# A change to a kernel

A Trainium2 kernel in raw Bass. Each change is traced through the code before it is run; then its result is given, and at the end why.

## The inputs

From the reference program:

~~~python
D_MODEL = 1024
BATCH = 1
SEQ = 128
DEPTH = 1
DEC_BATCH = 1
DEC_SEQ = 256
PAST_LEN = 128
GRID_W = 64
D_SSM = 512
SSM_GROUP = 16
N_SSM_GROUPS = D_SSM // SSM_GROUP
SSM_STATE = 64
N_DIR = 2
D_GMLP = D_MODEL - D_SSM
GMLP_HEADS = 4
GMLP_HEAD_DIM = D_GMLP // GMLP_HEADS
CHUNK = 128
D_MIX = D_SSM + D_GMLP
D_IN = D_SSM + 2 * D_GMLP
N_EXPERTS = 16
N_EXPERT_GROUPS = 4
EXPERTS_PER_GROUP = N_EXPERTS // N_EXPERT_GROUPS
TOP_K = 2
D_EXPERT = 512
N_MOD = 6
EPS = 1e-6
DT_MIN = 1e-3
DT_MAX = 1e-1
kernel_name = "hybrid_s5_gmlp_grouped_moe_diffusion_step"
~~~

The reference program's inputs, by name, type and shape:

~~~text
x_prompt: float32 [1, 128, 1024]
x_sample: float32 [1, 256, 1024]
c: float32 [1, 1024]
state_ssm_re: float32 [1, 1, 2, 32, 64]
state_ssm_im: float32 [1, 1, 2, 32, 64]
c_ctx: float32 [1024]
norm1_w: float32 [1, 1024]
norm2_w: float32 [1, 1024]
w_mod: float32 [1, 1024, 6144]
b_mod: float32 [1, 6144]
w_in: float32 [1, 1024, 1536]
ssm_a_re: float32 [1, 2, 32, 64]
ssm_a_im: float32 [1, 2, 32, 64]
ssm_log_dt: float32 [1, 2, 32]
ssm_b_re: float32 [1, 2, 32, 64, 16]
ssm_b_im: float32 [1, 2, 32, 64, 16]
ssm_c_re: float32 [1, 2, 32, 16, 64]
ssm_c_im: float32 [1, 2, 32, 16, 64]
ssm_d: float32 [1, 512]
w_glu: float32 [1, 512, 512]
gmlp_ln_w: float32 [1, 512]
gmlp_ln_b: float32 [1, 512]
gmlp_w_s: float32 [1, 4, 128, 128]
gmlp_b_s: float32 [1, 4, 128]
w_out: float32 [1, 1024, 1024]
router_w: float32 [1024, 16]
router_b: float32 [16]
w_gate: float32 [1, 16, 1024, 512]
w_up: float32 [1, 16, 1024, 512]
w_down: float32 [1, 16, 512, 1024]
final_norm_w: float32 [1024]
~~~

## The kernel

This version passes the check below. Parts that the changes do not touch are left out, as marked.

~~~python
from contextlib import ExitStack
import concourse.bass as bass
from concourse import mybir
F32 = mybir.dt.float32
I32 = mybir.dt.int32
U32 = mybir.dt.uint32
ALU = mybir.AluOpType
ACT = mybir.ActivationFunctionType
AX = mybir.AxisListType
P = 128
D = 1024
KD = D // P
DS = 512
NT = 3
CH = 4
NC = 97
TOK = NC * CH
T0 = [0, 132, 260]
GP = 16
Q = 2 * GP
ROWS = 98
LAT = 33
HEADS = 4
NE = 16
DE = 512
PAIRS = 2 * NT * P
SORTED = PAIRS + P
UNIT = 4096
EPS = 1e-6
PI = 3.141592653589793
BIG = 1.0e30
class Steps:
    def __init__(self, eng, sem):
        self.eng, self.sem, self.n = eng, sem, 0
    def __call__(self, ins):
        ins.then_inc(self.sem, 1)
        self.n += 1
        return self.n
    def settle(self, n=None):
        self.eng.wait_ge(self.sem, self.n if n is None else n)
def build(nc, io):
    ctx = ExitStack()
    with ctx:
        sems = {}
        def S(name):
            if name not in sems:
                sems[name] = ctx.enter_context(nc.semaphore(name))
            return sems[name]
        arena = ctx.enter_context(nc.sbuf_tensor("arena", [P, 9 * UNIT + 16128], F32))
        n_i = ctx.enter_context(nc.sbuf_tensor("n_i", [P, NE], I32))
        off_i = ctx.enter_context(nc.sbuf_tensor("off_i", [P, NE], I32))
        pos_u = ctx.enter_context(nc.sbuf_tensor("pos_u", [P, 8], U32))
        wts = ctx.enter_context(nc.sbuf_tensor("wts", [P, 8], F32))
        psum = ctx.enter_context(nc.psum_tensor("psum", [P, 8, 512], F32))
        bank = [psum[:, i, :] for i in range(8)]
        def view(off, *dims):
            n = 1
            for x in dims:
                n *= x
            v = arena[:, off:off + n]
            if len(dims) == 2:
                v = v.rearrange("p (a b) -> p a b", a=dims[0])
            if len(dims) == 3:
                v = v.rearrange("p (a b c) -> p a b c", a=dims[0], b=dims[1])
            if len(dims) == 4:
                v = v.rearrange("p (a b c d) -> p a b c d", a=dims[0], b=dims[1], c=dims[2])
            return v
        def slot(s):
            return s * UNIT
        F = 9 * UNIT
        X = view(F, NT, D)
        h1T = view(F + 3072, KD, TOK)
        yT = h1T
        U = view(F + 6176, GP, NC)
        L = view(F + 7728, GP, P)
# ... lines 76 to 80 left out
        BT = view(slot(7), 2, Q, 16)
        Bb = view(slot(7) + 1024, 2, Q, 16)
        Cbd = view(slot(8) + 2048, 2, Q, 32)
        CA = view(slot(3), 2, Q, P)
        BB = [view(slot(5), Q, P), view(slot(2), Q, P)]
        rawB = arena[0:64, slot(6):slot(6) + 2048]
        rawC = arena[0:64, F + 7728:F + 7728 + 2048]
        CT = view(F + 9776, 2, Q, 16)
        prod1 = view(F + 10800, Q, 16)
        prod2 = view(F + 11312, Q, 16)
        Bt = view(slot(7), 2, Q, P)
        V = view(slot(5), 2 * ROWS, 32)
        prm = slot(6) + 2176
        lnw = view(prm, DS)
        lnb = view(prm + 512, DS)
        bsr = view(prm + 1024, HEADS, P)
        wsraw = view(slot(2), HEADS, P)
        wsT = view(slot(2) + 512, HEADS, P)
        wout = [view(slot(7), KD, 512), view(slot(8), KD, 512)]
        g1rows = view(F + 6176, 2, D)
        abrows = view(F + 9776, 2, 2, D)
        modrows = arena[0:96, F + 8736:F + 8864]
        g2rows = view(F + 10240, 2, D)
        h2 = view(slot(6), NT, D)
        h2T = view(F + 3072, KD, NT * P)
        hsr = view(slot(7), 6, D)
        hTs = view(F + 3072, KD, SORTED)
        ystage = view(F + 12288, D)
        actT = view(F + 13312, 4, P)
        sg = view(F + 13824, 2, P)
        picked = view(slot(3), NT, 2, D)
        fnw = view(slot(5), D)
        cur = [F + 14928]
        def small(*dims):
            n = 1
            for x in dims:
                n *= x
            v = view(cur[0], *dims)
            cur[0] += n
            assert cur[0] <= F + 16128
            return v
        ident = small(P)
        vecT = small(P)
        sil = small(KD, 2)
        modT = small(6, 2, KD)
        aff1 = small(2, KD)
        Tre = small(2, 2, GP)
        Tim = small(2, 2, GP)
        dt1, dt2 = small(2, 2, GP), small(2, 2, GP)
        pt1, pt2 = small(2, 2, GP), small(2, 2, GP)
        st = small(32)
        fin = small(2, Q)
        epsc = small(1)
        bnst, bnag = small(6), small(6)
        pc = [prm]
        def temp(*dims):
            n = 1
            for x in dims:
                n *= x
            v = view(pc[0], *dims)
            pc[0] += n
            assert pc[0] <= slot(7)
            return v
# ... lines 144 to 157 left out
        hsd = nc.dram_tensor("sorted_tokens", (SORTED, D), F32, kind="Internal").ap()
        modd = nc.dram_tensor("modulation_rows", (6, 2, D), F32, kind="Internal").ap()
        ysd = nc.dram_tensor("sorted_outputs", (SORTED, D), F32, kind="Internal").ap()
# ... lines 161 to 165 left out
        wd = io["w_down"][0].rearrange("e (k p) n -> p e k n", p=P)
        def mod_half(m, h):
            return ("mod", 2 * m + h, w_mod[:, :, m * D + h * 512:m * D + h * 512 + 512])
        def in_part(n):
            return ("in", n, w_in[:, :, n * 512:n * 512 + 512])
        units = [mod_half(0, 0), mod_half(0, 1), mod_half(1, 0), mod_half(1, 1), in_part(0), in_part(1), in_part(2)] \
            + [mod_half(m, h) for m in range(2, 6) for h in range(2)]
        RING = 2
        GROUPS = 3
        EROUNDS = NE // GROUPS
        def chunk_dst(t, b):
            return U[32 * t:32 * t + 32, b:GP:4, :]
        def chunk_src(t, b):
            return psum[32 * b:32 * b + 32, 0:4, 0:TOK].rearrange("p c (j t) -> p t c j", t=CH)[:, t, :, :]
        def eunits(g):
            return view(slot(3 * g), KD, 512), view(slot(3 * g + 1), KD, 512), view(slot(3 * g + 2), 4, D)
        router_w = view(slot(6) + 3840, KD, NE)
        rbrow = view(slot(6) + 3968, NE)
        rc = [slot(6) + 3072]
        def rtemp(*dims):
            n = 1
            for x in dims:
                n *= x
            v = view(rc[0], *dims)
            rc[0] += n
            assert rc[0] <= slot(6) + 3840
            return v
# ... lines 193 to 201 left out
        FAM = "abc"
        block = ctx.enter_context(nc.Block())
        @block.sync
        def _(sp):
            def prologue_unit(i):
                if i >= RING:
                    sp.wait_ge(S("unit_used"), i - RING + 1)
                sp.dma_start(view(slot(i % RING), KD, 512), units[i][2]).then_inc(S(f"unit_in{i % RING}"), 16)
            sp.wait_ge(S("vec_in"), 5 * 16)
            prologue_unit(0)
# ... lines 212 to 223 left out
            sp.dma_start(wglu, io["w_glu"][0].rearrange("(k p) n -> p k n", p=P)).then_inc(S("wglu_in"), 16)
            sp.dma_start(lnw, io["gmlp_ln_w"][0].partition_broadcast(P)).then_inc(S("ln_in"), 16)
            sp.dma_start(lnb, io["gmlp_ln_b"][0].partition_broadcast(P)).then_inc(S("ln_in"), 16)
            sp.dma_start(bsr, io["gmlp_b_s"][0].partition_broadcast(P)).then_inc(S("ln_in"), 16)
            sp.wait_ge(S("bt_ready"), 16)
            sp.dma_start(wsraw, io["gmlp_w_s"][0].rearrange("h p q -> p h q")).then_inc(S("ws_in"), 16)
# ... lines 230 to 236 left out
            def load(g, e):
                for name, dst, w in zip(("gate", "up", "down"), eunits(g), (wg, wu, wd)):
                    if not isinstance(e, int) or e >= GROUPS:
                        for f in FAM:
                            if name == "gate":
                                sp.wait_ge(S(f"act_done_{f}"), (e - (GROUPS - 1)) * 4)
                            if name == "down":
                                sp.wait_ge(S(f"evac_v_{f}"), (e - (GROUPS - 1)) + 1)
                    src = w[:, e, :, :] if isinstance(e, int) else \
                        w[:, bass.ds(e, 1), :, :].rearrange("p o k n -> p (o k) n")
                    sp.dma_start(dst, src).then_inc(S(f"{name}_in{g}"), 16)
            sp.wait_ge(S("mod_rows_out"), 1)
            sp.dma_start(modd.rearrange("m s (k p) -> (m s k) p", p=P), modrows).then_inc(S("modd_in"), 16)
            sp.wait_ge(S("modd_in"), 16)
            sp.wait_ge(S("y_ready"), 4)
            sp.dma_start(g1rows.rearrange("p a b -> p (a b)"),
                         modd[2].rearrange("s d -> (s d)").partition_broadcast(P)).then_inc(S("g1_in"), 16)
            sp.wait_ge(S("states_copied"), 1)
            load(1, 1)
            sp.wait_ge(S("yt_done"), 4)
            for i, m in enumerate((4, 3)):
                sp.dma_start(abrows[:, i].rearrange("p a b -> p (a b)"),
                             modd[m].rearrange("s d -> (s d)").partition_broadcast(P)).then_inc(S("ab_in"), 16)
            sp.wait_ge(S("unit_used"), 15)
            load(0, 0)
            for t in range(6):
                if t == 0:
                    sp.wait_ge(S("tok_sent"), 16 * 7)
                sp.dma_start(hsr[:, t, :], hsd[t * P:(t + 1) * P, :]).then_inc(S(f"hs_in{t}"), 16)
            sp.wait_ge(S("hs_ready"), 12)
            sp.dma_start(g2rows.rearrange("p a b -> p (a b)"),
                         modd[5].rearrange("s d -> (s d)").partition_broadcast(P)).then_inc(S("g2_in"), 16)
            sp.wait_ge(S("routed"), 1)
            load(2, 2)
            with sp.Fori(1, EROUNDS) as r:
                for g in range(GROUPS):
                    load(g, r * GROUPS + g)
            load(0, NE - 1)
            for f in FAM:
                sp.wait_ge(S(f"evac_v_{f}"), NE - 2 + 1)
            sp.dma_start(fnw, io["final_norm_w"].partition_broadcast(P)).then_inc(S("fnw_in"), 16)
            sp.wait_ge(S("states_copied"), 1)
            for ri, name in enumerate(("out_re", "out_im")):
# ... lines 280 to 287 left out
        def _(pe):
            mm, tr = nc.tensor.matmul, nc.tensor.transpose
            pe.wait_ge(S("ident_ready"), 1)
            pe.wait_ge(S("vec_in"), 5 * 16)
            pe.wait_ge(S("d_in"), 4 * 16)
            tr(bank[7][:, 0:96], vrows[0:96, :], ident[0:96, 0:96]).then_inc(S("vec_ready"), 1)
            pe.wait_ge(S("a_in"), 4 * 16)
            tr(bank[6][:, 0:P], arow[:, :], ident[:, :])
            pe.wait_ge(S("adt_done"), 1)
            tr(bank[6][:, P:P + 64], adrow[0:64, :], ident[0:64, 0:64]).then_inc(S("acol_ready"), 1)
            def unit_wait(i):
                pe.wait_ge(S(f"unit_in{i % RING}"), 16 * (i // RING + 1))
                return view(slot(i % RING), KD, 512)
            def modulation(i, b):
                w = unit_wait(i)
                m, half = divmod(units[i][1], 2)
                for kk in range(4):
                    o = bank[b][:, 16 * m:16 * m + 16].rearrange("p (s k) -> p k s", s=2)[:, 4 * half + kk, :]
                    for k in range(KD):
                        last = mm(o, w[:, k, kk * P:(kk + 1) * P], sil[:, k, :], start=(k == 0), stop=(k == KD - 1))
                return last
            pe.wait_ge(S("sil_ready"), 1)
            for i in range(2):
                modulation(i, 5).then_inc(S("unit_used"), 1)
            pe.wait_ge(S("b_in"), 32)
            for h in range(16):
                last = tr(bank[h // 8][:, (h % 8) * 64:(h % 8) * 64 + 64],
                          rawB.rearrange("q (n h) -> q h n", h=16)[:, h, :], ident[0:64, 0:64])
            last.then_inc(S("bt_raw_ready"), 1)
            modulation(2, 5).then_inc(S("unit_used"), 1)
            pe.wait_ge(S("c_in"), 64)
            for h in range(16):
                last = tr(bank[2 + h // 8][:, (h % 8) * 64:(h % 8) * 64 + 64],
                          rawC[:, h * P:(h + 1) * P], ident[0:64, 0:64])
            last.then_inc(S("ct_raw_ready"), 1)
            modulation(3, 5).then_inc(S("unit_used"), 1)
            pe.wait_ge(S("xn_done"), 3)
            for k in range(KD):
                if k == 1:
                    pe.wait_ge(S("mod_a_copied"), 1)
                if k >= 2:
                    pe.wait_ge(S("h1_done"), k - 1)
                for t in range(NT):
                    last = tr(bank[4 + k % 2][:, T0[t]:T0[t] + P], xn[:, t, k * P:(k + 1) * P], ident[:, :])
                last.then_inc(S("xt_ready"), 1)
            def z_columns(w, c, out):
                for k in range(KD):
                    last = mm(out, w[:, k, c * P:(c + 1) * P], h1T[:, k, :], start=(k == 0), stop=(k == KD - 1))
                return last
            pe.wait_ge(S("h1_done"), KD)
            pe.wait_ge(S("gap_done"), 1)
            w = unit_wait(4)
            for c in range(4):
                pe.wait_ge(S("raw_copied"), 2)
                last = z_columns(w, c, bank[c][:, 0:TOK])
            last.then_inc(S("unit_used"), 1)
            pe.wait_ge(S("bb_done"), 1)
            pe.wait_ge(S("small_copied"), 2)
            for q in range(Q):
                out = bank[6 + q // 16][:, (q % 16) * 32:(q % 16) * 32 + 32]
# ... lines 348 to 360 left out
            for n in range(16):
                if n >= 4:
                    pe.wait_ge(S("v_copied"), n - 3)
                for ri in range(2):
                    for j in range(2):
# ... lines 366 to 370 left out
            for c in range(4):
                if c >= 2:
                    pe.wait_ge(S("ug_done"), c - 1)
                last = z_columns(w, c, bank[4 + c % 2][:, 0:TOK])
                last.then_inc(S("zu_ready") if c < 3 else S("unit_used"), 1)
            w = unit_wait(6)
            pe.wait_ge(S("lk_copied"), 1)
            for t in range(NT):
                b = (7, 4, 5)[t]
                if t > 0:
                    pe.wait_ge(S("ug_done"), t + 2)
                for k in range(KD):
                    last = mm(bank[b][:, :], h1T[:, k, T0[t]:T0[t] + P], w[:, k, :],
                              start=(k == 0), stop=(k == KD - 1))
                last.then_inc(S("zv_ready") if t < 2 else S("unit_used"), 1)
            pe.wait_ge(S("ws_in"), 16)
            pe.wait_ge(S("vg_done"), 2)
            for h in range(HEADS):
                last = tr(bank[4][:, h * P:(h + 1) * P], wsraw[:, h, :], ident[:, :])
            last.then_inc(S("ws_ready"), 1)
            pe.wait_ge(S("ws_copied"), 1)
            pe.wait_ge(S("vg_done"), 3)
            for t in range(NT):
                pe.wait_ge(S("vn_done"), t + 1)
                b = (7, 5, 6)[t]
                for h in range(HEADS):
                    last = mm(bank[b][:, h * P:(h + 1) * P], vn[:, t, h * P:(h + 1) * P], wsT[:, h, :],
                              start=True, stop=True)
                last.then_inc(S("spatial_ready"), 1)
            pe.wait_ge(S("lat_states"), 1)
            pe.wait_ge(S("ctx_states"), 1)
            pe.wait_ge(S("v_copied"), 16)
            for b in range(4):
                for c in range(4):
                    gp = 4 * c + b
                    out = bank[b][:, c * NC:(c + 1) * NC]
                    mm(out, L[:, gp, :], U[:, gp, :], start=True, stop=False)
                    for d in range(2):
                        for ri in range(2):
                            last = mm(out, CA[:, ri, d * GP + gp, :],
                                      V[:, d * ROWS + d:d * ROWS + d + NC, ri * GP + gp],
                                      start=False, stop=(d == 1 and ri == 1))
                last.then_inc(S("y_ready"), 1)
            pe.wait_ge(S("fin_done"), 1)
            tr(bank[4][0:64, 0:P], fin.rearrange("p a b -> p (a b)"), ident[:, :]).then_inc(S("states_ready"), 1)
            pe.wait_ge(S("yg_done"), 3)
            for i in range(7, 11):
                modulation(i, 5).then_inc(S("unit_used"), 1)
            pe.wait_ge(S("wglu_in"), 16)
            pe.wait_ge(S("g_done"), 16)
            for c in range(4):
                for k in range(4):
                    last = mm(bank[c][:, 0:TOK], wglu[:, k, c * P:(c + 1) * P], gT[:, k, :],
                              start=(k == 0), stop=(k == 3))
                last.then_inc(S("glu_ready"), 1)
            for i in range(11, 15):
                modulation(i, 5).then_inc(S("unit_used"), 1)
            pe.wait_ge(S("mod_b_done"), 1)
            tr(bank[7][0:96, 0:P], modT.rearrange("p m s k -> p (m s k)"), ident[:, :]).then_inc(S("mod_rows_ready"), 1)
            pe.wait_ge(S("yt_done"), 4)
            pe.wait_ge(S("wout_in"), 32)
            for n in range(6):
                if n == 0:
                    pe.wait_ge(S("yg_done"), 3)
                    pe.wait_ge(S("states_copied"), 1)
                    pe.wait_ge(S("mod_rows_out"), 1)
                if n >= 4:
                    pe.wait_ge(S("x1_done"), n - 3)
                t, h = divmod(n, 2)
                for k in range(KD):
                    last = mm(bank[4 + n % 4][:, :], yT[:, k, T0[t]:T0[t] + P], wout[h][:, k, :],
                              start=(k == 0), stop=(k == KD - 1))
                last.then_inc(S("wo_ready"), 1)
            for n in range(6):
                t, h = divmod(n, 2)
                pe.wait_ge(S("h2_done"), t + 1)
                if n >= 4:
                    pe.wait_ge(S("h2t_copied"), n - 3)
                for kk in range(4):
                    k = 4 * h + kk
                    last = tr(bank[n % 4][:, kk * P:(kk + 1) * P], h2[:, t, k * P:(k + 1) * P], ident[:, :])
# ... lines 452 to 482 left out
            def one_pass(f, e, g, width, start):
                wgt, wup, wdn = eunits(g)
                for j in range(4):
                    for c, w in ((0, wgt), (P, wup)):
                        for k in range(KD):
                            last = mm(bank[j][:, c:c + width], w[:, k, j * P:(j + 1) * P],
                                      hTs[:, k, bass.ds(start, width)], start=(k == 0), stop=(k == KD - 1))
                    last.then_inc(S(f"gu_ready_{f}"), 1)
            def down(f, e, g, width):
                wdn = eunits(g)[2]
                for h in range(2):
                    for j in range(4):
                        last = mm(bank[4 + h][0:width, :], actT[:, j, 0:width], wdn[:, j, h * 512:h * 512 + 512],
                                  start=(j == 0), stop=(j == 3))
                    last.then_inc(S(f"down_ready_{f}"), 1)
# ... lines 498 to 531 left out
        def _(act):
            A = nc.scalar.activation
# ... lines 534 to 545 left out
            act.wait_ge(S("phase_done"), 1)
            A(tp[5][:, :], adcol[:, 0, :], ACT.Exp).then_inc(S("trig_done"), 1)
            A(sincos_out, sincos_in, ACT.Sin).then_inc(S("trig_done"), 1)
            act.wait_ge(S("small_copied"), 1)
            A(sil.rearrange("p k s -> p s k"), vecT[:, 0:16].rearrange("p (s k) -> p s k", s=2),
              ACT.Silu).then_inc(S("sil_ready"), 1)
            act.wait_ge(S("x_in"), 48)
            for t in range(NT):
                n = a(A(xn[:, t, :], X[:, t, :], ACT.Square, accum_out=st[:, t:t + 1]))
            a.settle()
            A(st[:, 3:6], st[:, 0:3], ACT.Sqrt, bias=epsc[:, 0:1], scale=1.0 / D).then_inc(S("root_done"), 1)
            act.wait_ge(S("rstd_done"), 1)
            for t in range(NT):
                A(xn[:, t, :], X[:, t, :], ACT.Copy, scale=st[:, 6 + t:7 + t]).then_inc(S("xn_done"), 1)
            act.wait_ge(S("aff1_done"), 1)
            for k in range(KD):
                act.wait_ge(S("xt_ready"), k + 1)
                b = bank[4 + k % 2]
                A(h1T[:, k, 0:P], b[:, 0:P], ACT.Identity, bias=modT[:, 0, 0, k:k + 1], scale=aff1[:, 0, k:k + 1])
                A(h1T[:, k, T0[1]:TOK], b[:, T0[1]:TOK], ACT.Identity, bias=modT[:, 0, 1, k:k + 1],
                  scale=aff1[:, 1, k:k + 1]).then_inc(S("h1_done"), 1)
            act.wait_ge(S("unit_used"), 5)
            for b in range(2):
                for t in range(CH):
                    last = A(chunk_dst(t, b), chunk_src(t, b), ACT.Copy)
            last.then_inc(S("u_done_a"), 1)
            act.wait_ge(S("lk_ready"), 1)
# ... lines 573 to 579 left out
            for n in range(16):
                act.wait_ge(S("v_ready"), n + 1)
                dr, g0 = (2 * n) // GP, (2 * n) % GP
                for ri in range(2):
                    last = A(Vr[:, dr, ri, g0:g0 + 2, 1 - dr:1 - dr + NC],
                             bank[n % 4][:, 2 * ri * NC:2 * ri * NC + 2 * NC].rearrange("p (g j) -> p g j", g=2),
                             ACT.Copy)
                last.then_inc(S("v_copied"), 1)
            for c in range(4):
                act.wait_ge(S("zu_ready") if c < 3 else S("unit_used"), c + 1 if c < 3 else 6)
                A(ugT[:, c, :], bank[4 + c % 2][:, 0:TOK], ACT.Gelu_apprx_tanh).then_inc(S("ug_done"), 1)
            for t in range(NT):
                act.wait_ge(S("zv_ready") if t < 2 else S("unit_used"), t + 1 if t < 2 else 7)
                A(vn[:, t, :], bank[(7, 4, 5)[t]][:, :], ACT.Gelu_apprx_tanh).then_inc(S("vg_done"), 1)
            act.wait_ge(S("ln_var"), 1)
            A(st[:, 16:19], st[:, 12:15], ACT.Sqrt, bias=epsc[:, 0:1]).then_inc(S("ln_root"), 1)
            act.wait_ge(S("spatial_ready"), 3)
            for b in range(4):
                act.wait_ge(S("y_ready"), b + 1)
                for t in range(CH):
                    A(gT[32 * b:32 * b + 32, :, :].rearrange("p c (j t) -> p t c j", t=CH)[:, t, :, :],
                      bank[b][32 * t:32 * t + 32, 0:4 * NC].rearrange("p (c j) -> p c j", c=4),
# ... lines 602 to 611 left out
            for n in range(6):
                act.wait_ge(S("h2t_ready"), n + 1)
                t, h = divmod(n, 2)
                A(h2T[:, 4 * h:4 * h + 4, t * P:(t + 1) * P], bank[n % 4][:, :].rearrange("p (a b) -> p a b", a=4),
                  ACT.Copy).then_inc(S("h2t_copied"), 1)
            act.wait_ge(S("logits_ready"), 1)
            A(r1.rearrange("p a b -> p (a b)"), bank[4][:, 0:NT * NE], ACT.Exp, scale=-1.0).then_inc(S("exp_done"), 1)
            for n in range(0, 12, 2):
                act.wait_ge(S("hs_ready"), n + 1)
                t, h = divmod(n, 2)
                A(hTs[:, 4 * h:4 * h + 4, t * P:(t + 1) * P], bank[n % 4][:, :].rearrange("p (a b) -> p a b", a=4),
                  ACT.Copy).then_inc(S("hs_copied_a"), 1)
            act.wait_ge(S("int_done"), 1)
            act.wait_ge(S("tok_sent"), 16 * 7)
# ... lines 626 to 628 left out
            def one_pass(f, e, i, start):
# ... lines 630 to 638 left out
                else:
                    act.wait_ge(S("written_a" if f == "b" else "written_b"), (e + 2) * 16)
                A(ystage[:, 0:512], bank[4][:, :], ACT.Copy).then_inc(S(f"evac_a_{f}"), 1)
                act.wait_ge(S(f"evac_a_{f}"), e + 2)
                act.wait_ge(S(f"evac_v_{f}"), e + 2)
                act.dma_start(ysd[bass.ds(start + P * i, P), :], ystage[:, :]).then_inc(S(f"written_{f}"), 16)
            def expert(e):
                start = act.value_load(off_i[0:1, bass.ds(e, 1)], min_val=0, max_val=PAIRS)
                one_pass("a", e, 0, start)
                for i, f in enumerate("bc", 1):
                    n = act.value_load(n_i[0:1, bass.ds(e, 1)], min_val=0, max_val=NT * P)
                    with act.If(n > P * i):
                        start = act.value_load(off_i[0:1, bass.ds(e, 1)], min_val=0, max_val=PAIRS - P * i)
                        one_pass(f, e, i, start)
                    with act.Else():
                        act.sem_inc(S(f"silu_done_{f}"), 4)
                        act.sem_inc(S(f"evac_a_{f}"), 1)
                        act.sem_inc(S(f"written_{f}"), 16)
# ... lines 657 to 665 left out
        def _(dve):
            V_ = nc.vector
            d = Steps(dve, S("dve_own"))
            def v(ins):
                d(ins)
                d.settle()
# ... lines 672 to 675 left out
            tt(adrow[0:64, :].rearrange("q (t n) -> q t n", t=2), arow[0:64, :].rearrange("q (t n) -> q t n", t=2),
               dtr[0:64, 0:2].unsqueeze(2).broadcast_to([64, 2, 64]), ALU.mult).then_inc(S("adt_done"), 1)
            dve.wait_ge(S("vec_ready"), 1)
            cp(vecT[:, 0:96], bank[7][:, 0:96]).then_inc(S("small_copied"), 1)
            dve.wait_ge(S("acol_ready"), 1)
            d(cp(acol.rearrange("p a b -> p (a b)"), bank[6][:, 0:P]))
            d(cp(s0c.rearrange("p a b -> p (a b)"), bank[6][:, 64:P]))
            v(cp(adcol.rearrange("p a b -> p (a b)"), bank[6][:, P:P + 64]))
            dve.sem_inc(S("small_copied"), 1)
# ... lines 685 to 695 left out
            dve.wait_ge(S("root_done"), 1)
            V_.reciprocal(st[:, 6:9], st[:, 3:6]).then_inc(S("rstd_done"), 1)
            dve.wait_ge(S("trig_done"), 2)
            d(V_.memset(pw[:, 0, 0, :], 1.0))
# ... lines 700 to 702 left out
            def cmul(o, x, y):
                d(tt(tp[0][:, :], x[:, 0, :], y[:, 0, :], ALU.mult))
                d(tt(tp[1][:, :], x[:, 1, :], y[:, 1, :], ALU.mult))
                d(tt(tp[2][:, :], x[:, 0, :], y[:, 1, :], ALU.mult))
                v(tt(tp[3][:, :], x[:, 1, :], y[:, 0, :], ALU.mult))
                d(tt(o[:, 0, :], tp[0][:, :], tp[1][:, :], ALU.subtract))
                v(tt(o[:, 1, :], tp[2][:, :], tp[3][:, :], ALU.add))
# ... lines 710 to 735 left out
            def over_h(x, n=16):
                return x.unsqueeze(2).broadcast_to([P, Q, n])
            def halves(o, in0, in1, op):
                for g in range(2):
                    part = slice(64 * g, 64 * g + 64)
                    d(tt(o[part, :, 16 * g:16 * g + 16], in0[part], in1[part], op))
# ... lines 742 to 751 left out
            for t in range(CH):
                if t == 1:
                    dve.wait_ge(S("ct_raw_ready"), 1)
                    for i in range(2):
                        cp(CT.rearrange("p r q h -> p h (r q)")[:, 8 * i:8 * i + 8, :],
                             bank[2 + i][:, :].rearrange("p (h q) -> p h q", h=8)).then_inc(S("raw_copied"), 1)
                    dve.wait_ge(S("raw_copied"), 2)
                if t == 2:
                    dve.wait_ge(S("unit_used"), 4)
                    v(tt(modT[:, 0:2], bank[5][:, 0:32].rearrange("p (m s k) -> p m s k", m=2, s=2),
                         vecT[:, 32:48].rearrange("p (m k) -> p m k", m=2).unsqueeze(2).broadcast_to([P, 2, 2, KD]),
                         ALU.add))
                    dve.sem_inc(S("mod_a_copied"), 1)
                    stt(aff1, modT[:, 1], 1.0, vecT[:, 16:24].unsqueeze(1).broadcast_to([P, 2, KD]),
                        ALU.add, ALU.mult).then_inc(S("aff1_done"), 1)
                for o, x, y, op in ((0, 0, 1, ALU.subtract), (1, 1, 0, ALU.add)):
# ... lines 768 to 788 left out
            dve.sem_inc(S("params_done"), 1)
            dve.wait_ge(S("unit_used"), 5)
            for b in range(2, 4):
                for t in range(CH):
# ... lines 793 to 805 left out
            for gp in range(GP):
                d(stt(L[:, gp, :], ident[:, :], vecT[:, 80 + gp:81 + gp], L[:, gp, :], ALU.mult, ALU.add))
            dve.wait_ge(S("v_copied"), 16)
            d.settle()
            d(V_.memset(V[:, 0, :], 0.0))
# ... lines 811 to 813 left out
            def row_pair(f, b):
                return V[:, f:b + 1:b - f, :].rearrange("p d (i g) -> p d i g", i=2)
# ... lines 816 to 832 left out
            bv = bnag[:, 0:6].rearrange("p (t m) -> p m t", m=2)
            cp(st[:, 12:15], bv[:, 1, :]).then_inc(S("ln_var"), 1)
            dve.wait_ge(S("ln_root"), 1)
            v(V_.reciprocal(st[:, 20:23], st[:, 16:19]))
            for t in range(NT):
# ... lines 838 to 841 left out
            dve.wait_ge(S("ws_ready"), 1)
            cp(wsT.rearrange("p a b -> p (a b)"), bank[4][:, :]).then_inc(S("ws_copied"), 1)
            for t in range(NT):
                dve.wait_ge(S("spatial_ready"), t + 1)
                o = yT[:, 4:8, T0[t]:T0[t] + P]
                v(tt(o, bank[(7, 5, 6)[t]][:, :].rearrange("p (a b) -> p a b", a=4), bsr, ALU.add))
                tt(o, o, ugT[:, :, T0[t]:T0[t] + P], ALU.mult).then_inc(S("yg_done"), 1)
            dve.wait_ge(S("ctx_states"), 1)
            d(cp(fin[:, :, 0:GP], V[:, LAT - 1, :].rearrange("p (i g) -> p i g", i=2)))
            cp(fin[:, :, GP:Q], V[:, ROWS, :].rearrange("p (i g) -> p i g", i=2)).then_inc(S("fin_done"), 1)
            dve.wait_ge(S("states_ready"), 1)
            cp(statesT[0:64, :], bank[4][0:64, 0:P]).then_inc(S("states_copied"), 1)
            for c in range(4):
                dve.wait_ge(S("sgm_done"), c + 1)
                tt(yT[:, c, :], gT[:, c, :], sgm[:, c, :], ALU.mult).then_inc(S("yt_done"), 1)
            dve.wait_ge(S("unit_used"), 15)
            for q in range(2):
                v(tt(modT[:, 2:6].rearrange("p m s k -> p s m k")[:, q], bank[5][:, 32:96].rearrange(
                    "p (m s k) -> p s m k", m=4, s=2)[:, q], vecT[:, 48:80].rearrange("p (m k) -> p m k", m=4), ALU.add))
            stt(modT[:, 4], modT[:, 4], 1.0, vecT[:, 24:32].unsqueeze(1).broadcast_to([P, 2, KD]),
                ALU.add, ALU.mult).then_inc(S("mod_b_done"), 1)
            dve.wait_ge(S("mod_rows_ready"), 1)
            cp(modrows, bank[7][0:96, 0:P]).then_inc(S("mod_rows_out"), 1)
            dve.wait_ge(S("g1_in"), 16)
            for n in range(6):
                t, h = divmod(n, 2)
                c = slice(h * 512, h * 512 + 512)
                dve.wait_ge(S("wo_ready"), n + 1)
                v(tt(xtmp[:, :], bank[4 + n % 4][:, :], g1rows[:, min(t, 1), c], ALU.mult))
                tt(X[:, t, c], X[:, t, c], xtmp[:, :], ALU.add).then_inc(S("x1_done"), 1)
                if n < 5:
                    dve.wait_ge(S("x1_done"), n + 1)
            dve.wait_ge(S("ab_in"), 32)
            for t in range(NT):
                dve.wait_ge(S("root2_done"), t + 1)
                v(V_.reciprocal(st[:, 6 + t:7 + t], st[:, 3 + t:4 + t]))
                v(stt(h2[:, t, :], X[:, t, :], st[:, 6 + t:7 + t], abrows[:, 0, min(t, 1), :], ALU.mult, ALU.mult))
                tt(h2[:, t, :], h2[:, t, :], abrows[:, 1, min(t, 1), :], ALU.add).then_inc(S("h2_done"), 1)
            flat = "p a b -> p (a b)"
            row16 = desc[:, :].unsqueeze(1).broadcast_to([P, NT, NE])
            row4 = desc[:, 12:16].unsqueeze(1).broadcast_to([P, NT, 4])
            dve.wait_ge(S("exp_done"), 1)
            dve.wait_ge(S("tri_done"), 1)
            v(ts(r1.rearrange(flat), r1.rearrange(flat), 1.0, None, ALU.add))
            v(V_.reciprocal(sig.rearrange(flat), r1.rearrange(flat)))
            v(tt(sel, sig, rbrow[:, :].unsqueeze(1).broadcast_to([P, NT, NE]), ALU.add))
            quad = sel.rearrange("p t (g e) -> p e t g", e=4)
            d(tt(g1, quad[:, 0], quad[:, 1], ALU.max))
# ... lines 890 to 897 left out
            def first_max(o, x, n, prio, scratch):
                v(V_.tensor_reduce(q1[:, 0:NT], x, AX.X, ALU.max))
                v(tt(scratch, x, q1[:, 0:NT].unsqueeze(2).broadcast_to([P, NT, n]), ALU.is_equal))
                v(tt(scratch, scratch, prio, ALU.mult))
                v(V_.tensor_reduce(q1[:, 0:NT], scratch, AX.X, ALU.max))
                v(tt(o, scratch, q1[:, 0:NT].unsqueeze(2).broadcast_to([P, NT, n]), ALU.is_equal))
# ... lines 904 to 941 left out
            def one_pass(f, e):
                for j in range(4):
                    dve.wait_ge(S(f"silu_done_{f}"), e * 4 + j + 1)
                    tt(actT[:, j, :], sg[:, j % 2, :], bank[j][:, P:2 * P], ALU.mult).then_inc(S(f"act_done_{f}"), 1)
                dve.wait_ge(S(f"down_ready_{f}"), e * 2 + 2)
                if f == "a":
                    for x in FAM:
                        dve.wait_ge(S(f"written_{x}"), (e + 1) * 16)
                else:
                    dve.wait_ge(S("written_a" if f == "b" else "written_b"), (e + 2) * 16)
                cp(ystage[:, 512:D], bank[5][:, :]).then_inc(S(f"evac_v_{f}"), 1)
            def expert(e):
                one_pass("a", e)
                for i, f in enumerate("bc"):
                    n = dve.value_load(n_i[0:1, bass.ds(e, 1)], min_val=0, max_val=NT * P)
                    with dve.If(n > P * (i + 1)):
                        one_pass(f, e)
                    with dve.Else():
                        dve.sem_inc(S(f"act_done_{f}"), 4)
                        dve.sem_inc(S(f"evac_v_{f}"), 1)
# ... lines 962 to 978 left out
        def _(pool):
            G = nc.gpsimd
            p = Steps(pool, S("pool_own"))
            def w(ins):
                p(ins)
                p.settle()
# ... lines 985 to 1002 left out
            G.memset(h1T[:, :, P:T0[1]], 0.0).then_inc(S("gap_done"), 1)
            pool.wait_ge(S("x_in"), 48)
            pool.wait_ge(S("v_init"), 1)
            for s in range(32):
                f, b = s, ROWS + LAT - 1 - s
# ... lines 1008 to 1016 left out
            last.then_inc(S("ctx_states"), 1)
            pool.wait_ge(S("yg_done"), 3)
            pool.dma_start(router_w, io["router_w"].rearrange("(k p) n -> p k n", p=P)).then_inc(S("rw_in"), 16)
            pool.dma_start(rbrow, io["router_b"].partition_broadcast(P)).then_inc(S("rw_in"), 16)
            p(G.memset(ones[:, :], 1.0))
            w(G.memset(tri[:, :], 1.0))
            p(G.affine_select(out=tri[:, :], in_=tri[:, :], compare_op=ALU.is_gt, fill=0.0, base=0,
                              pattern=[[1, P]], channel_multiplier=-1))
            w(G.iota(desc_i, [[-1, NE]], base=NE, channel_multiplier=0))
            G.tensor_copy(desc[:, :], desc_i).then_inc(S("tri_done"), 1)
            pool.wait_ge(S("rw_in"), 32)
            pool.wait_ge(S("routed"), 1)
            for k in range(2):
                for t in range(NT):
                    pool.indirect_dma_start(
                        out=hsd, out_offset=bass.IndirectOffsetOnAxis(ap=pos_u[:, 3 * k + t:3 * k + t + 1], axis=0),
                        in_=h2[:, t, :], in_offset=None).then_inc(S("tok_sent"), 16)
            pool.dma_start(ysd[PAIRS:SORTED, :], h2[:, 0, :]).then_inc(S("tok_sent"), 16)
            G.memset(hTs[:, :, PAIRS:SORTED], 0.0).then_inc(S("pad_done"), 1)
            for f in FAM:
                pool.wait_ge(S(f"written_{f}"), 16 * (NE + 1))
            for t in range(NT):
                for k in range(2):
                    pool.indirect_dma_start(
                        out=picked[:, t, k, :], out_offset=None, in_=ysd,
                        in_offset=bass.IndirectOffsetOnAxis(ap=pos_u[:, 3 * k + t:3 * k + t + 1], axis=0)
                    ).then_inc(S(f"picked_in{t}"), 16)
IN_NAMES = ["x_prompt", "x_sample", "c", "state_ssm_re", "state_ssm_im", "c_ctx", "norm1_w", "norm2_w", "w_mod",
# ... lines 1045 to 1047 left out
OUTS = [("out_p", (1, 128, 1024)), ("out_s", (1, 256, 1024)), ("out_re", (1, 1, 2, 32, 64)),
        ("out_im", (1, 1, 2, 32, 64))]
def kernel(**inputs):
# ... lines 1051 to 1054 left out
    arrays, io = {}, {}
    for name in IN_NAMES:
        a = np.ascontiguousarray(inputs[name])
        arrays[f"in_{name}"] = a
        io[name] = nc.dram_tensor(f"in_{name}", a.shape, mybir.dt.from_np(a.dtype), kind="ExternalInput").ap()
    for name, shape in OUTS:
        io[name] = nc.dram_tensor(name, shape, F32, kind="ExternalOutput").ap()
# ... lines 1062 to 1065 left out
~~~

## The check

Each version is built for the chip and then run in the instruction-level simulator with its race detector on. The run must end, and the outputs must be finite and agree with the reference within bounds. A version can fail by a data race, a semaphore race, a deadlock, NaN or inf, wrong values, a read of memory that it has not written, or a refusal by the build. The simulator fills memory that was never written with NaN and refuses most reads of bytes that still belong to an earlier tile.

## Change 1, to the kernel above

~~~diff
--- before.py
+++ after.py
@@ -99,7 +99,9 @@
         wout = [view(slot(7), KD, 512), view(slot(8), KD, 512)]
         g1rows = view(F + 6176, 2, D)
         abrows = view(F + 9776, 2, 2, D)
-        modrows = arena[0:96, F + 8736:F + 8864]
+        mrow1 = arena[0:2, slot(8):slot(8) + 2048]
+        n2rows = view(F + 13872, D)
+        mrow = arena[0:2, slot(2) + 1024:slot(2) + 4096]
         g2rows = view(F + 10240, 2, D)
         h2 = view(slot(6), NT, D)
         h2T = view(F + 3072, KD, NT * P)
@@ -122,7 +124,7 @@
         ident = small(P)
         vecT = small(P)
         sil = small(KD, 2)
-        modT = small(6, 2, KD)
+        modT = small(2, 2, KD)
         aff1 = small(2, KD)
         Tre = small(2, 2, GP)
         Tim = small(2, 2, GP)
@@ -169,8 +171,9 @@
         def in_part(n):
             return ("in", n, w_in[:, :, n * 512:n * 512 + 512])
         units = [mod_half(0, 0), mod_half(0, 1), mod_half(1, 0), mod_half(1, 1), in_part(0), in_part(1), in_part(2)] \
-            + [mod_half(m, h) for m in range(2, 6) for h in range(2)]
+            + [mod_half(m, h) for m in (2, 4, 3, 5) for h in range(2)]
         RING = 2
+        NPRE = 13
         GROUPS = 3
         EROUNDS = NE // GROUPS
         def chunk_dst(t, b):
@@ -245,16 +248,16 @@
                     src = w[:, e, :, :] if isinstance(e, int) else \
                         w[:, bass.ds(e, 1), :, :].rearrange("p o k n -> p (o k) n")
                     sp.dma_start(dst, src).then_inc(S(f"{name}_in{g}"), 16)
-            sp.wait_ge(S("mod_rows_out"), 1)
-            sp.dma_start(modd.rearrange("m s (k p) -> (m s k) p", p=P), modrows).then_inc(S("modd_in"), 16)
+            sp.wait_ge(S("y_ready"), 4)
             sp.wait_ge(S("modd_in"), 16)
-            sp.wait_ge(S("y_ready"), 4)
             sp.dma_start(g1rows.rearrange("p a b -> p (a b)"),
                          modd[2].rearrange("s d -> (s d)").partition_broadcast(P)).then_inc(S("g1_in"), 16)
             sp.wait_ge(S("states_copied"), 1)
             load(1, 1)
             sp.wait_ge(S("yt_done"), 4)
+            sp.dma_start(n2rows, io["norm2_w"][0].partition_broadcast(P)).then_inc(S("n2_in"), 16)
             for i, m in enumerate((4, 3)):
+                sp.wait_ge(S("modd_in"), 16 * (i + 2))
                 sp.dma_start(abrows[:, i].rearrange("p a b -> p (a b)"),
                              modd[m].rearrange("s d -> (s d)").partition_broadcast(P)).then_inc(S("ab_in"), 16)
             sp.wait_ge(S("unit_used"), 15)
@@ -264,6 +267,7 @@
                     sp.wait_ge(S("tok_sent"), 16 * 7)
                 sp.dma_start(hsr[:, t, :], hsd[t * P:(t + 1) * P, :]).then_inc(S(f"hs_in{t}"), 16)
             sp.wait_ge(S("hs_ready"), 12)
+            sp.wait_ge(S("modd_in"), 16 * 4)
             sp.dma_start(g2rows.rearrange("p a b -> p (a b)"),
                          modd[5].rearrange("s d -> (s d)").partition_broadcast(P)).then_inc(S("g2_in"), 16)
             sp.wait_ge(S("routed"), 1)
@@ -298,29 +302,40 @@
             def unit_wait(i):
                 pe.wait_ge(S(f"unit_in{i % RING}"), 16 * (i // RING + 1))
                 return view(slot(i % RING), KD, 512)
-            def modulation(i, b):
+            def modulation(i, b, bias):
                 w = unit_wait(i)
-                m, half = divmod(units[i][1], 2)
-                for kk in range(4):
-                    o = bank[b][:, 16 * m:16 * m + 16].rearrange("p (s k) -> p k s", s=2)[:, 4 * half + kk, :]
-                    for k in range(KD):
-                        last = mm(o, w[:, k, kk * P:(kk + 1) * P], sil[:, k, :], start=(k == 0), stop=(k == KD - 1))
+                out = bank[b][0:2, :]
+                for k in range(KD):
+                    last = mm(out, sil[:, k, :], w[:, k, :], start=(k == 0), stop=(k == KD - 1 and not bias))
+                if bias:
+                    last.then_inc(S("unit_used"), 1)
+                    for kk in range(4):
+                        c = 32 + 4 * units[i][1] + kk
+                        last = mm(out[:, kk * P:(kk + 1) * P], vecT[:, c:c + 1].broadcast_to([P, 2]), ident[:, :],
+                                  start=False, stop=(kk == 3))
                 return last
             pe.wait_ge(S("sil_ready"), 1)
-            for i in range(2):
-                modulation(i, 5).then_inc(S("unit_used"), 1)
+            pe.wait_ge(S("small_copied"), 1)
+            modulation(0, 4, False).then_inc(S("unit_used"), 1)
+            modulation(1, 7, False).then_inc(S("unit_used"), 1)
             pe.wait_ge(S("b_in"), 32)
             for h in range(16):
                 last = tr(bank[h // 8][:, (h % 8) * 64:(h % 8) * 64 + 64],
                           rawB.rearrange("q (n h) -> q h n", h=16)[:, h, :], ident[0:64, 0:64])
             last.then_inc(S("bt_raw_ready"), 1)
-            modulation(2, 5).then_inc(S("unit_used"), 1)
+            pe.wait_ge(S("mrow_done"), 1)
+            modulation(2, 4, False).then_inc(S("unit_used"), 1)
             pe.wait_ge(S("c_in"), 64)
             for h in range(16):
                 last = tr(bank[2 + h // 8][:, (h % 8) * 64:(h % 8) * 64 + 64],
                           rawC[:, h * P:(h + 1) * P], ident[0:64, 0:64])
             last.then_inc(S("ct_raw_ready"), 1)
-            modulation(3, 5).then_inc(S("unit_used"), 1)
+            pe.wait_ge(S("mrow_done"), 2)
+            modulation(3, 7, False).then_inc(S("unit_used"), 1)
+            pe.wait_ge(S("mrow_done"), 4)
+            for i in range(16):
+                last = tr(bank[5][:, 2 * i:2 * i + 2], mrow1[0:2, i * P:(i + 1) * P], ident[0:2, 0:2])
+            last.then_inc(S("mod_a_ready"), 1)
             pe.wait_ge(S("xn_done"), 3)
             for k in range(KD):
                 if k == 1:
@@ -383,6 +398,11 @@
                     last = mm(bank[b][:, :], h1T[:, k, T0[t]:T0[t] + P], w[:, k, :],
                               start=(k == 0), stop=(k == KD - 1))
                 last.then_inc(S("zv_ready") if t < 2 else S("unit_used"), 1)
+            pe.wait_ge(S("v_copied"), 16)
+            for i in range(7, NPRE):
+                if i >= 9:
+                    pe.wait_ge(S("mrow_done"), i - 4)
+                modulation(i, (i + 1) % 2, True).then_inc(S("mrow_ready"), 1)
             pe.wait_ge(S("ws_in"), 16)
             pe.wait_ge(S("vg_done"), 2)
             for h in range(HEADS):
@@ -397,9 +417,12 @@
                     last = mm(bank[b][:, h * P:(h + 1) * P], vn[:, t, h * P:(h + 1) * P], wsT[:, h, :],
                               start=True, stop=True)
                 last.then_inc(S("spatial_ready"), 1)
+            for i in range(NPRE, 15):
+                pe.wait_ge(S("mrow_done"), i - 4)
+                modulation(i, (i + 1) % 2, True).then_inc(S("mrow_ready"), 1)
+            pe.wait_ge(S("mrow_done"), 12)
             pe.wait_ge(S("lat_states"), 1)
             pe.wait_ge(S("ctx_states"), 1)
-            pe.wait_ge(S("v_copied"), 16)
             for b in range(4):
                 for c in range(4):
                     gp = 4 * c + b
@@ -413,9 +436,6 @@
                 last.then_inc(S("y_ready"), 1)
             pe.wait_ge(S("fin_done"), 1)
             tr(bank[4][0:64, 0:P], fin.rearrange("p a b -> p (a b)"), ident[:, :]).then_inc(S("states_ready"), 1)
-            pe.wait_ge(S("yg_done"), 3)
-            for i in range(7, 11):
-                modulation(i, 5).then_inc(S("unit_used"), 1)
             pe.wait_ge(S("wglu_in"), 16)
             pe.wait_ge(S("g_done"), 16)
             for c in range(4):
@@ -423,17 +443,12 @@
                     last = mm(bank[c][:, 0:TOK], wglu[:, k, c * P:(c + 1) * P], gT[:, k, :],
                               start=(k == 0), stop=(k == 3))
                 last.then_inc(S("glu_ready"), 1)
-            for i in range(11, 15):
-                modulation(i, 5).then_inc(S("unit_used"), 1)
-            pe.wait_ge(S("mod_b_done"), 1)
-            tr(bank[7][0:96, 0:P], modT.rearrange("p m s k -> p (m s k)"), ident[:, :]).then_inc(S("mod_rows_ready"), 1)
             pe.wait_ge(S("yt_done"), 4)
             pe.wait_ge(S("wout_in"), 32)
             for n in range(6):
                 if n == 0:
                     pe.wait_ge(S("yg_done"), 3)
                     pe.wait_ge(S("states_copied"), 1)
-                    pe.wait_ge(S("mod_rows_out"), 1)
                 if n >= 4:
                     pe.wait_ge(S("x1_done"), n - 3)
                 t, h = divmod(n, 2)
@@ -549,6 +564,9 @@
             act.wait_ge(S("small_copied"), 1)
             A(sil.rearrange("p k s -> p s k"), vecT[:, 0:16].rearrange("p (s k) -> p s k", s=2),
               ACT.Silu).then_inc(S("sil_ready"), 1)
+            def first_rows(i):
+                act.wait_ge(S("unit_used"), i + 1)
+                A(mrow1[:, i * 512:(i + 1) * 512], bank[(4, 7)[i % 2]][0:2, :], ACT.Copy).then_inc(S("mrow_done"), 1)
             act.wait_ge(S("x_in"), 48)
             for t in range(NT):
                 n = a(A(xn[:, t, :], X[:, t, :], ACT.Square, accum_out=st[:, t:t + 1]))
@@ -557,6 +575,8 @@
             act.wait_ge(S("rstd_done"), 1)
             for t in range(NT):
                 A(xn[:, t, :], X[:, t, :], ACT.Copy, scale=st[:, 6 + t:7 + t]).then_inc(S("xn_done"), 1)
+            for i in range(4):
+                first_rows(i)
             act.wait_ge(S("aff1_done"), 1)
             for k in range(KD):
                 act.wait_ge(S("xt_ready"), k + 1)
@@ -591,8 +611,21 @@
             for t in range(NT):
                 act.wait_ge(S("zv_ready") if t < 2 else S("unit_used"), t + 1 if t < 2 else 7)
                 A(vn[:, t, :], bank[(7, 4, 5)[t]][:, :], ACT.Gelu_apprx_tanh).then_inc(S("vg_done"), 1)
-            act.wait_ge(S("ln_var"), 1)
-            A(st[:, 16:19], st[:, 12:15], ACT.Sqrt, bias=epsc[:, 0:1]).then_inc(S("ln_root"), 1)
+            def ln_root():
+                act.wait_ge(S("ln_var"), 1)
+                A(st[:, 16:19], st[:, 12:15], ACT.Sqrt, bias=epsc[:, 0:1]).then_inc(S("ln_root"), 1)
+            for i in range(8):
+                m = (2, 4, 3, 5)[i // 2]
+                c = (i // 2) % 3 * D + (i % 2) * 512
+                if i == 6:
+                    act.wait_ge(S("modd_in"), 16)
+                if i == NPRE - 7:
+                    ln_root()
+                act.wait_ge(S("mrow_ready"), i + 1)
+                A(mrow[:, c:c + 512], bank[i % 2][0:2, :], ACT.Copy).then_inc(S("mrow_done"), 1)
+                if i % 2 == 1:
+                    act.wait_ge(S("mrow_done"), i + 5)
+                    act.dma_start(modd[m], mrow[:, c - 512:c + 512]).then_inc(S("modd_in"), 16)
             act.wait_ge(S("spatial_ready"), 3)
             for b in range(4):
                 act.wait_ge(S("y_ready"), b + 1)
@@ -757,8 +790,8 @@
                              bank[2 + i][:, :].rearrange("p (h q) -> p h q", h=8)).then_inc(S("raw_copied"), 1)
                     dve.wait_ge(S("raw_copied"), 2)
                 if t == 2:
-                    dve.wait_ge(S("unit_used"), 4)
-                    v(tt(modT[:, 0:2], bank[5][:, 0:32].rearrange("p (m s k) -> p m s k", m=2, s=2),
+                    dve.wait_ge(S("mod_a_ready"), 1)
+                    v(tt(modT, bank[5][:, 0:32].rearrange("p (m k s) -> p m s k", m=2, s=2),
                          vecT[:, 32:48].rearrange("p (m k) -> p m k", m=2).unsqueeze(2).broadcast_to([P, 2, 2, KD]),
                          ALU.add))
                     dve.sem_inc(S("mod_a_copied"), 1)
@@ -854,14 +887,6 @@
             for c in range(4):
                 dve.wait_ge(S("sgm_done"), c + 1)
                 tt(yT[:, c, :], gT[:, c, :], sgm[:, c, :], ALU.mult).then_inc(S("yt_done"), 1)
-            dve.wait_ge(S("unit_used"), 15)
-            for q in range(2):
-                v(tt(modT[:, 2:6].rearrange("p m s k -> p s m k")[:, q], bank[5][:, 32:96].rearrange(
-                    "p (m s k) -> p s m k", m=4, s=2)[:, q], vecT[:, 48:80].rearrange("p (m k) -> p m k", m=4), ALU.add))
-            stt(modT[:, 4], modT[:, 4], 1.0, vecT[:, 24:32].unsqueeze(1).broadcast_to([P, 2, KD]),
-                ALU.add, ALU.mult).then_inc(S("mod_b_done"), 1)
-            dve.wait_ge(S("mod_rows_ready"), 1)
-            cp(modrows, bank[7][0:96, 0:P]).then_inc(S("mod_rows_out"), 1)
             dve.wait_ge(S("g1_in"), 16)
             for n in range(6):
                 t, h = divmod(n, 2)
@@ -872,6 +897,7 @@
                 if n < 5:
                     dve.wait_ge(S("x1_done"), n + 1)
             dve.wait_ge(S("ab_in"), 32)
+            dve.wait_ge(S("a2_done"), 1)
             for t in range(NT):
                 dve.wait_ge(S("root2_done"), t + 1)
                 v(V_.reciprocal(st[:, 6 + t:7 + t], st[:, 3 + t:4 + t]))
@@ -1025,6 +1051,11 @@
             w(G.iota(desc_i, [[-1, NE]], base=NE, channel_multiplier=0))
             G.tensor_copy(desc[:, :], desc_i).then_inc(S("tri_done"), 1)
             pool.wait_ge(S("rw_in"), 32)
+            pool.wait_ge(S("n2_in"), 16)
+            pool.wait_ge(S("ab_in"), 32)
+            w(G.tensor_scalar(abrows[:, 0], abrows[:, 0], 1.0, None, ALU.add))
+            G.tensor_tensor(abrows[:, 0], abrows[:, 0], n2rows[:, :].unsqueeze(1).broadcast_to([P, 2, D]),
+                            ALU.mult).then_inc(S("a2_done"), 1)
             pool.wait_ge(S("routed"), 1)
             for k in range(2):
                 for t in range(NT):
~~~

### Trace

1. Hunks in order.
 - Views: `modrows` goes. `mrow1` (slot 8, 0..2048), `n2rows` (F+13872..14896) and `mrow` (slot 2, 1024..4096) come in.
 - `modT` shrinks from 96 to 32 columns.
 - `units` order becomes m = 2, 4, 3, 5, with `NPRE = 13`.
 - SP: the modd store is removed. Waits on `modd_in` become 16, 32, 48 and 64, and the `n2rows` load is added.
 - PE: `modulation` outputs rows `[0:2, 512]` with an optional bias matmul. It uses banks 4/7, then 0/1, and transposes `mrow1` into bank 5. Semaphores are `mrow_ready` and `mod_a_ready`.
 - PE: units 7..14 move ahead of y, and the old modulation blocks and their waits go.
 - ACT: `first_rows`, the eight-trip row loop, and four `act.dma_start(modd[m], ...)`.
 - DVE: `modT` comes from bank 5, the old mod_b block goes, and `a2_done` is waited.
 - Pool: 1+scale, times `n2rows`.

2. New matmul operands. `sil[:, k, :]` is [128,2] stationary and `w[:, k, :]` is [128,512] moving, so the output is 2 x 512 fp32, one whole bank. The bias matmul has stationary `vecT[:, c:c+1].broadcast_to([P, 2])` and moving `ident`, so out[s, n] = vecT[n, c]. For units[7] = ("mod", 4), c = 48 + kk, which is 32 + 8m + 4*half + kk with m=2. That matches the old `vecT[:, 48:80]` for m=2..5. The bias uses `start=False` inside the group opened at k=0, so it adds. Legal and correct.

3. First four units. Unit 0 uses bank 4 and unit 1 uses bank 7. Does bank 7 still hold the vec transpose? `small_copied >= 1` closes that. Unit 2 reuses bank 4 after `mrow_done >= 1`, and unit 3 reuses bank 7 after 2. Sixteen transposes of [2,128] fill bank 5 columns 2i..2i+2 after `mrow_done >= 4`. With i = 8m+k the layout is (m k s), and the DVE rearrange reads exactly that. The x transposes in bank 4 at k=0 follow the same wait. Bank 5 at k=1 waits `mod_a_copied`.

4. Could this prefix hang? ACT reaches `first_rows` after `xn_done`, which needs `rstd_done` from DVE before its t loop. PE unit 2 needs `mrow_done` 1, which needs only unit 0. DVE at t==1 needs `ct_raw_ready`, which follows unit 2; at t==2 it needs `mod_a_ready`. No cycle appears in the printed lines.

5. Units 7..14. Banks: i=7 gives 0, i=8 gives 1. V copies out of banks 0-3 end at `v_copied` 16, which is waited first. Unit 9 waits `mrow_done` 5 (four first rows plus trip 0). Unit 12 waits 8, and unit 14 waits 10. The y matmuls into banks 0-3 wait 12. All these increments come from ACT alone.

6. LayerNorm interlock. On trip i=6 (`NPRE - 7`) ACT calls `ln_root()` before `mrow_ready >= 7`. PE has finished unit 12 and then needs `vn_done`, which needs `ln_root`. ACT gets there after trip 5, whose `mrow_ready` 6 is unit 12. Unit 13 then waits `mrow_done` 9, given by trip 4. This does not cycle. The SP issue of units 13 and 14 lies partly in left-out lines and stays open.

7. `mrow` space. Slot 2 also holds `BB[1]`, read by the V matmuls; `v_copied >= 16` precedes `mrow_ready`. `wsraw` and `wsT` occupy 0..1024, below `mrow`. Trips write c = 0, 512, 1024, 1536, 2048, 2560, 0, 512. Trips 6 and 7 overwrite what the first store, `modd[2]`, reads.

8. What closes that overwrite? `act.wait_ge(S("modd_in"), 16)` at i=6. Stores outstanding by then: trip 1 (m=2), trip 3 (m=4) and trip 5 (m=3), each `.then_inc(S("modd_in"), 16)`, with no completion wait between them. Up to 48 increments can therefore feed a wait for 16. The Trainium skill on DMA bandwidth and descriptors says a DMA's 16 is a count of independently finishing engines, and that two in-flight DMAs sharing a semaphore can satisfy the earlier wait early. It also says completion is not FIFO per issuing engine. The common ACT queue therefore does not close it.

9. With numbers: the modd[m] destination is [2, 1024], so if its slow dimension stays 2, k is at most 2. By the skill's account the sequencer posts 14 at once for such a copy. Two stores give 28 before any data has landed, so 16 is met with the first store possibly still reading `mrow`. The wait does not identify its increment.

10. The SP waits share the defect. `modd_in >= 16` before `g1rows` can be met by stores 2 and 3. For `abrows`, 32 must mean stores 1 and 2, yet stores 3 and 4 may be in flight; 48 has the same problem with store 4. Only 64 is unambiguous. The surrounding code gives successive loads their own semaphores, `hs_in{t}` and `picked_in{t}`, or waits for a full total, as with `tok_sent` 16*7.

11. A second consequence: `load(0, 0)` writes its down weights into slot 2, all 4096 columns. Before it SP has waited `modd_in` 48 and `unit_used` 15. The fourth store, issued at trip 7, reads `mrow[:, 0:1024]`; its 64 is waited only after `hs_ready` 12. `yt_done` shows that ACT passed the issue point, not that the read ended. No printed line orders the two, though part of ACT (lines 602 to 611) is left out. This is a possible data race, later than step 8.

12. The remainder. `n2rows` ends at F+14896, below the smalls at F+14928, and is read under `n2_in` 16. `sg` overlaps it but is written only in the expert phase, after routing, which depends on h2 and so on `a2_done`. Pool operands are SBUF only, and 1+scale times norm weight matches the removed `stt`. The shrunken `modT` frees space.

13. Weighing: arithmetic, banks and handshakes hold. The shared `modd_in` is met first, at ACT trip 6, with three unordered 16-increments behind a wait for 16. It holds for any schedule the checker must consider. The slot 2 overlap comes later. The forecast is a semaphore race, with a data race as runner-up.

Verdict before the run: it fails with a semaphore race (chance of passing: 13 in 100).

### Result

The version failed with a semaphore race.

~~~text
SemaphoreRace: Activation (I-3528) waits for semaphore $114 modd_in >= 16, which can be met by Activation (I-3514) (incremented it to 16) and also by Activation (I-3526) (incremented it to 48): on hardware the wait may pass after either.
~~~

## Trying a fix

Step 8 names the fault: trip 6 of Activation's row loop (I-3528) waits `modd_in >= 16`, which I-3514's 16 or I-3526's 48 can meet. Each store needs its own semaphore. Step 10's SP waits share the slip; step 11's slot 2 overlap needs the fourth store's wait before `load(0, 0)`.

~~~diff
--- before.py
+++ after.py
@@ -250,5 +250,5 @@
                     sp.dma_start(dst, src).then_inc(S(f"{name}_in{g}"), 16)
             sp.wait_ge(S("y_ready"), 4)
-            sp.wait_ge(S("modd_in"), 16)
+            sp.wait_ge(S("modd_in2"), 16)
             sp.dma_start(g1rows.rearrange("p a b -> p (a b)"),
                          modd[2].rearrange("s d -> (s d)").partition_broadcast(P)).then_inc(S("g1_in"), 16)
@@ -258,8 +258,9 @@
             sp.dma_start(n2rows, io["norm2_w"][0].partition_broadcast(P)).then_inc(S("n2_in"), 16)
             for i, m in enumerate((4, 3)):
-                sp.wait_ge(S("modd_in"), 16 * (i + 2))
+                sp.wait_ge(S(f"modd_in{m}"), 16)
                 sp.dma_start(abrows[:, i].rearrange("p a b -> p (a b)"),
                              modd[m].rearrange("s d -> (s d)").partition_broadcast(P)).then_inc(S("ab_in"), 16)
             sp.wait_ge(S("unit_used"), 15)
+            sp.wait_ge(S("modd_in5"), 16)
             load(0, 0)
             for t in range(6):
@@ -268,5 +269,4 @@
                 sp.dma_start(hsr[:, t, :], hsd[t * P:(t + 1) * P, :]).then_inc(S(f"hs_in{t}"), 16)
             sp.wait_ge(S("hs_ready"), 12)
-            sp.wait_ge(S("modd_in"), 16 * 4)
             sp.dma_start(g2rows.rearrange("p a b -> p (a b)"),
                          modd[5].rearrange("s d -> (s d)").partition_broadcast(P)).then_inc(S("g2_in"), 16)
@@ -619,5 +619,5 @@
                 c = (i // 2) % 3 * D + (i % 2) * 512
                 if i == 6:
-                    act.wait_ge(S("modd_in"), 16)
+                    act.wait_ge(S("modd_in2"), 16)
                 if i == NPRE - 7:
                     ln_root()
@@ -626,5 +626,5 @@
                 if i % 2 == 1:
                     act.wait_ge(S("mrow_done"), i + 5)
-                    act.dma_start(modd[m], mrow[:, c - 512:c + 512]).then_inc(S("modd_in"), 16)
+                    act.dma_start(modd[m], mrow[:, c - 512:c + 512]).then_inc(S(f"modd_in{m}"), 16)
             act.wait_ge(S("spatial_ready"), 3)
             for b in range(4):
~~~

Each of `modd_in2` to `modd_in5` gets one increment of 16, so a wait for 16 can be met only by its own store. `load(0, 0)` now follows the end of all four reads of `mrow`. Activation issues the stores before its y copies, so the earlier SP wait adds no cycle. Three more semaphores are needed. The left-out order of units 13 and 14 and the left-out tenants of the new views could still hide a fault. Chance of passing: 77 in 100.

The patched version passed the check.

The pass confirms that `modd_in2` to `modd_in5` remove the ambiguous waits; the patched version was not run on a chip. It cures the fault and keeps the change. `sp.wait_ge(S("modd_in5"), 16)` was not tested alone. It orders more than the overlap needs: the gate and up loads of `load(0, 0)`, into slots 0 and 1, wait as well, though only the down load touches `mrow`. The pass dispels the forecast's two doubts about left-out lines for the simulator.

## Why change 1 failed

A wait for a count is safe only if no increment left unordered against it can stand in for those it counts. The Trainium skill's DMA page gives the reason. Before the change a single store fed `modd_in`.

A chip could be harmed (not run): with k at most 2, two stores post at least 28 at once, so trips 6 and 7 may overwrite `mrow` columns 0 to 1024 during the first store's read.

The trace in hindsight. Steps 8 and 9 decided the case. Step 4 is inexact in "which needs only unit 0": ACT reaches `first_rows` after `x_in` 48 and `rstd_done`, and the sentence before it names the latter. Its no-cycle finding is unaffected. Step 7's "read by the V matmuls" rests on left-out lines, and the printed load of `wsraw` into slot 2 after `bt_ready` 16 suggests an earlier last use of `BB[1]`; the case does not turn on it. Step 10 is inexact on `picked_in{t}`: two gathers, k = 0 and 1, feed each of those semaphores, so they are not one per load as `hs_in{t}` is. Its finding on the SP waits is unaffected.

The overlap of step 11 is closed in the patched version, where SP waits for the fourth store before `load(0, 0)`. The failing run reported only the semaphore race, so no run showed that overlap as a fault. The pass settles for the simulator the open supply of units 13 and 14 in step 6, which rested on left-out lines, as step 11 partly did.

To carry over. When several DMAs feed one semaphore, ask at each wait whether every increment that it does not count is ordered after the wait or after the increments that it counts. If one is ordered after neither, the count does not identify which DMA finished.
